# A change to a kernel

A Trainium2 kernel in raw Bass. Each change is traced through the code before it is run; then its result is given, and at the end why.

## The inputs

From the reference program:

~~~python
D_MODEL = 1024
BATCH = 1
SEQ = 512
DEPTH = 1
CHUNK = 64
EPS = 1e-6
A_HEADS = 8
A_KV_HEADS = 2
A_HEAD_DIM = 64
A_GROUP = A_HEADS // A_KV_HEADS
A_WINDOW = 128
A_WINDOW_CHUNKS = A_WINDOW // CHUNK
REL_BUCKETS = 32
REL_MAX_DIST = 128
B_HEADS = 4
B_KEY_DIM = 128
B_VAL_DIM = 128
B_CONV = 4
B_CONV_CH = 2 * B_HEADS * B_KEY_DIM + B_HEADS * B_VAL_DIM
MEM_LEN = 256
X_HEADS = 4
X_HEAD_DIM = 128
N_GROUPS = 4
EXPERTS_PER_GROUP = 8
N_EXPERTS = N_GROUPS * EXPERTS_PER_GROUP
TOP_K_IN_GROUP = 2
D_EXPERT = 256
IN_SIZES = (A_HEADS * A_HEAD_DIM, A_KV_HEADS * A_HEAD_DIM, A_KV_HEADS * A_HEAD_DIM,
            B_HEADS * B_KEY_DIM, B_HEADS * B_KEY_DIM, B_HEADS * B_VAL_DIM, B_HEADS * B_VAL_DIM,
            B_HEADS, B_HEADS, D_MODEL, D_MODEL)
IN_COLS = sum(IN_SIZES)
kernel_name = "hybrid_swa_gdn_hmoe_block"
~~~

The reference program's inputs, by name, type and shape:

~~~text
x: float32 [1, 512, 1024]
mem: float32 [1, 256, 1024]
rel_bias_table: float32 [32, 8]
norm_mix_g: float32 [1, 1024]
w_in: float32 [1, 1024, 4872]
a_sink: float32 [1, 8]
b_conv_w: float32 [1, 4, 1536]
b_A_log: float32 [1, 4]
b_dt_bias: float32 [1, 4]
b_norm_g: float32 [1, 128]
w_up_a: float32 [1, 512, 1024]
w_up_b: float32 [1, 512, 1024]
w_out: float32 [1, 1024, 1024]
norm_x_g: float32 [1, 1024]
norm_mem_g: float32 [1, 1024]
w_cq: float32 [1, 1024, 512]
w_ck: float32 [1, 1024, 512]
w_cv: float32 [1, 1024, 512]
w_co: float32 [1, 512, 1024]
norm_ffn_g: float32 [1, 1024]
w_group_router: float32 [1, 1024, 4]
b_group_router: float32 [1, 4]
w_expert_router: float32 [1, 1024, 32]
b_expert_router: float32 [1, 32]
w_exp_gate: float32 [1, 32, 1024, 256]
w_exp_up: float32 [1, 32, 1024, 256]
w_exp_down: float32 [1, 32, 256, 1024]
norm_final_g: float32 [1024]
~~~

## The kernel

This version passes the check below. Parts that the changes do not touch are left out, as marked.

~~~python
import itertools
from contextlib import ExitStack
import numpy as np
import concourse.bass as bass
from concourse import mybir
F32 = mybir.dt.float32
F32R = mybir.dt.float32r
I32 = mybir.dt.int32
ALU = mybir.AluOpType
ACT = mybir.ActivationFunctionType
AX = mybir.AxisListType.X
P = 128
T = 512
NT = T // P
D = 1024
KD = D // P
EPS = 1e-6
A_HEADS, A_DIM, WIN = 8, 64, 64
# ... lines 19 to 23 left out
NM = MEM // P
# ... lines 25 to 34 left out
LEVELS = [1, 2, 4, 8, 16, 32, 64]
BANKS = 8
TURN = 32
RING = 3
# ... lines 39 to 42 left out
DEEP = 3
LAG = 4
BIG = 1e30
C_AQ, C_AK, C_BQ, C_BZ, C_AB, C_GA, C_GB = 0, 512, 768, 2304, 2816, 2824, 3848
# ... lines 47 to 92 left out
def job_order():
    jobs = [("vec",)] + [("hT", "mix", t, q) for t in range(NT) for q in range(2)]
    jobs += [("z", 0, 0), ("z", 0, 1), ("conv", 0)]
    for i in range(1, 12):
# ... lines 97 to 99 left out
        if i >= 3 and i - 3 < 8:
            jobs.append(("ss", i - 3))
    jobs += [("ab_k",), ("z", 1, 0), ("ab",), ("z", 1, 1), ("gcum",)]
    jobs += [("ak",), ("av",)] + [("aq", j) for j in range(4)]
    def chunk_pair(a, b):
        out = []
        for kind in ("G", "kk", "qk", "tA", "tk", "tAT", "tv"):
            out += [(kind, a), (kind, b)]
# ... lines 108 to 112 left out
        for c in (a, b):
            out += [("u", c)] + [("o1", c)] * (c > 0) + [("S", c)] * (c < NT - 1) + [("o2", c)]
        return out
    delta = chunk_pair(0, 1) + chunk_pair(2, 3)
    pieces = [("gp", f, kk) if kk < KD - 1 else ("ga", f) for f in range(8) for kk in range(KD)]
    for job in delta:
        jobs.append(job)
        for _ in range(pieces_after(job)):
            jobs += pieces[:1]
            pieces = pieces[1:]
# ... lines 123 to 137 stand in the diff
    tail = [("xv", 0), ("xp", 2), ("xv", 1), ("co", 0), ("xp", 3), ("xv", 2), ("T", 0), ("co", 1), ("rt", 0),
            ("xv", 3), ("T", 1), ("co", 2), ("rt", 1), ("pos", 0), ("T", 2)]
    for stage, t in tail:
        if stage in ("xv", "rt", "pos"):
            jobs.append((stage, t))
        else:
            jobs += [("hT", "ffn", t, q) if stage == "T" else (stage, t, q) for q in range(2)]
# ... lines 145 to 158 stand in the diff
    k = job[0]
    if k == "conv":
        return [("w_in", C_BQ + 256 * (job[1] // 2))]
    if k == "z":
        return [("w_in", C_BZ + 256 * job[1])]
    if k == "aq":
        return [("w_in", C_AQ + 128 * (job[1] // 2))]
    if k in ("ak", "av"):
        return [("w_in", C_AK)]
    if k in ("gp", "ga"):
        return [("w_in", C_GA + 256 * (job[1] // 2))]
    if k == "gb":
# ... lines 171 to 178 stand in the diff
        return [("cv", 256 * job[1])]
    if k == "cq":
        return [("cq", 256 * (job[1] // 2))]
    if k == "co":
        return [("co", 512 * job[2])]
    return []
def program(nc, x, mem, rel_bias_table, norm_mix_g, w_in, a_sink, b_conv_w, b_A_log, b_dt_bias, b_norm_g,
            w_up_a, w_up_b, w_out, norm_x_g, norm_mem_g, w_cq, w_ck, w_cv, w_co, norm_ffn_g,
            w_group_router, b_group_router, w_expert_router, b_expert_router,
            w_exp_gate, w_exp_up, w_exp_down, norm_final_g, consts, dest_ids, pad_list, out):
    jobs = job_order()
    at = {job: n for n, job in enumerate(jobs)}
    nth = {}
    for who in ("act", "dve"):
        for n, job in enumerate(j for j in jobs if emptied_by(j) == who):
            nth[job] = n + 1
    xmax_count, xsum_count, sums_after, count = {}, {}, {}, 0
    for hp in range(2):
        for t in range(NT):
            job = ("xs", t, hp)
            xmax_count[job] = count = count + 1
            sums_after[job] = [("xs", t - 1, hp)] * (t > 0) + [job] * (t == NT - 1)
# ... lines 201 to 203 left out
    for job in jobs:
# ... lines 205 to 208 left out
    place = {c: n for n, c in enumerate(chunks)}
    first_use = {}
    for job in jobs:
        for c in chunks_of(job):
            first_use.setdefault(c, job)
# ... lines 214 to 220 stand in the diff
        split_at[said.get(c) or first_use[split_chunks[m - 1]]] = m
    def before_part(m):
        return split_chunks[m - 2] if m >= 2 else None
    bank_index, before_in_bank, held, turn_no = {}, {}, {}, 0
    for n, job in enumerate(jobs):
# ... lines 226 to 231 stand in the diff
        before_in_bank[job] = held.get(bank_index[job])
        held[bank_index[job]] = job
    bias_rows = nc.dram_tensor("bias_rows", (A_HEADS, WIN, BIAS_W), F32, kind="Internal").ap()
    h_rows = nc.dram_tensor("h_rows", (T, D), F32, kind="Internal").ap()
    slot_dest = nc.dram_tensor("slot_dest", (SLOTS, 1), I32, kind="Internal").ap()
    y_half = nc.dram_tensor("y_half", (2 * 2 * T, D // 2), F32, kind="Internal").ap()
    with ExitStack() as ctx:
# ... lines 239 to 243 left out
        xres = sb("xres", [P, NT, D])
        with nc.sbuf_tensor("y_hi", [P, KD, T], F32R) as y_hi:
            pass
        hT = sb("hT", [P, KD, T])
        rows = sb("rows", [P, 2, D])
# ... lines 249 to 257 left out
        with nc.sbuf_tensor("arena", [P, arena_words], F32) as arena:
# ... lines 259 to 307 left out
        cv = arena[:, 15360:16384].rearrange("p (m c) -> p m c", m=NM)
        hT_flat = hT[:, :, :].rearrange("p k t -> p (k t)")
        x_row = [hT_flat[:, D * t:D * t + D] for t in range(NT)]
# ... lines 311 to 331 left out
        squares, var, rstd, newton = cut(20), cut(32), cut(32), cut(32)
# ... lines 333 to 349 left out
        before = cut(160, "p (t e) -> p t e", t=NT + 1)
# ... lines 351 to 375 left out
        lead_in, lead_hi, diag_ready = sem("lead_in"), sem("lead_hi"), sem("diag_ready")
        mem_in = sem("mem_in")
        gains_in = sem("gains_in")
        chunk_in = [sem(f"chunk_in{i}") for i in range(RING)]
        w_hi, w_lo = sem("w_hi"), sem("w_lo")
        h_hi_ready = {k: sem("h_hi_" + k) for k in ("mix", "x", "y", "m", "ox")}
        h_lo_ready = {k: sem("h_lo_" + k) for k in ("mix", "x", "y", "m")}
# ... lines 383 to 385 left out
        squared = sem("squared")
        rstd_ready = sem("rstd_ready")
        rows_ready = sem("rows_ready")
# ... lines 389 to 440 left out
            def after(ins, s=own):
                ins.then_inc(s, 1)
                eng.wait_ge(s, count(s))
# ... lines 444 to 447 left out
        def job_done(eng, job):
            eng.wait_ge(done, at[job] + 1)
        def job_empty(eng, job):
            eng.wait_ge(emptied[emptied_by(job)], nth[job])
        def chunk(c):
            return ring[:, place[c] % RING, :]
# ... lines 454 to 467 left out
        def landed(c):
# ... lines 469 to 481 left out
        def zs_of(job):
            _, n, tp = job
# ... lines 484 to 489 left out
        NORM_TILES = {"mix": 0, "mem": NT, "x": NT + NM}
        HALF = P // 2
# ... lines 492 to 495 left out
        first = [
# ... lines 497 to 501 left out
        small = [
# ... lines 503 to 505 left out
            (w_ab[:, :, 0:8], w_in[0, :, C_AB:C_AB + 8].rearrange("(k p) c -> p k c", p=P)),
# ... lines 507 to 514 left out
        FIRST, SMALL, LATE = 16 * len(first), 16 * len(small), 16 * len(late)
# ... lines 516 to 520 left out
                with eng.Fori(0, EXPERTS, 1) as e:
                    yield r, e, r * EXPERTS + e - EXPERTS
        block = ctx.enter_context(nc.Block())
        def chunk_source(c, lo):
# ... lines 525 to 531 stand in the diff
            w = arena[:, b * EW:(b + 1) * EW] if b < UNROLL - 1 else ring[:, :, :].rearrange("p r w -> p (r w)")
            return [w[:, 0:KD * FE].rearrange("p (k f) -> p k f", k=KD),
                    w[:, KD * FE:2 * KD * FE].rearrange("p (k f) -> p k f", k=KD),
                    w[:, 2 * KD * FE:EW].rearrange("p (k n) -> p k n", k=2)]
        def expert_sources(e):
            pick = bass.ds(e, 1) if not isinstance(e, int) else slice(e, e + 1)
# ... lines 538 to 541 left out
        def _(sp):
            for t in range(NT):
                sp.dma_start(xres[:, t, :], x[0, t * P:(t + 1) * P, :]).then_inc(x_in[t], 16)
            def load_part(b, i):
                sp.dma_start(expert_parts(b)[i], expert_sources(b)[i]).then_inc(w_loaded[b], 16)
            for n, c in enumerate(chunks):
                if n >= RING:
                    chunk_free(sp, chunks[n - RING])
                if n == 0:
                    lead_dst, lead_src = chunk(c).rearrange("p (k c) -> p k c", k=KD), w_in[0, :, c[1]:c[1] + 256].rearrange("(k p) c -> p k c", p=P)
                    sp.dma_start(lead_dst[:, 0:4], lead_src[:, 0:4]).then_inc(lead_in, 16)
                for v, j in itertools.product(range(2), range(2)) if interleaved(c) else []:
                    dst = chunk(c).rearrange("p (k j v c) -> p k j v c", j=2, v=2, c=HALF)[:, :, j, v, :]
# ... lines 555 to 561 stand in the diff
                if n == RING - 1:
                    for dst, src in small:
                        sp.dma_start(dst, src).then_inc(small_in, 16)
                if n == RING + 1:
                    for dst, src in late:
                        sp.dma_start(dst, src).then_inc(late_in, 16)
                if n == place[("w_in", C_GB + 768)]:
                    job_done(sp, ("o2", NT - 1))
                    sp.dma_start(mem_rows, mem[0].rearrange("(t p) d -> p t d", p=P)).then_inc(mem_in, 16)
                if n == place[("ub", 512)]:
# ... lines 572 to 578 stand in the diff
                if n == place[("co", 0)]:
                    job_done(sp, ("ck", 1))
                    for i in range(3):
                        load_part(1, i)
            job_done(sp, ("cq", X_HEADS - 1))
# ... lines 584 to 588 left out
            job_done(sp, ("xs", NT - 1, 1))
            load_part(2, 0)
            job_done(sp, ("xv", NT - 1))
            load_part(2, 1)
            job_done(sp, ("co", NT - 1, 1))
# ... lines 594 to 613 left out
            with sp.If(most > CAP):
                sp.wait_ge(down_done, EXPERTS)
                sp.wait_ge(listed, 16 * 2 * NT)
                for r, e, n in rounds(sp):
                    sp.wait_ge(more_down, n + 1)
                    for lo in (0, CAP):
                        sp.dma_start(y_all[lo:lo + CAP, :], slot_dest.rearrange("(s e) o -> s (e o)", e=EXPERTS)[bass.ds(r * CAP, CAP), :]).then_inc(more_idx_in, 16)
                    for part, src in zip(expert_parts(UNROLL - 1), expert_sources(e)):
                        sp.dma_start(part, src).then_inc(more_w, 16)
# ... lines 623 to 629 left out
            for t in range(NT):
                sp.wait_ge(*((early_fin, t + 1) if t < 2 else (fin_ready, t - 1)))
                sp.dma_start(out[0, t * P:(t + 1) * P, :], xres[:, t, :]).then_inc(out_done, 16)
            sp.wait_ge(out_done, 16 * NT)
        @block.gpsimd
        def _(pool):
            after, _, _, _ = steps(pool, step["pool"])
            after(pool.memset(w_ab[:, :, 8:32], 0.0), ab_clear)
            after(pool.memset(neg_half, -0.5))
            def low_part(m):
# ... lines 640 to 642 left out
                pool.wait_ge(chunk_in[place[c] % RING], landed(c))
                pool.wait_ge(w_hi, m + 1)
                low, full, high = [by_row(tile)[:, :, split_columns(c)] for tile in (low_of_chunk(c), chunk(c), high_of_chunk(c).bitcast(F32))]
                after(pool.tensor_tensor(low, full, high, ALU.subtract), w_lo)
            def low_of_hT(phase, t):
                pool.wait_ge(h_hi_ready[phase], 2 * t + 2)
# ... lines 649 to 651 left out
            for half, ready in enumerate((lead_hi, w_hi)):
                s = slice(half * CHUNK_W // 2, (half + 1) * CHUNK_W // 2)
                pool.wait_ge(ready, 1)
# ... lines 655 to 658 left out
            for job in jobs:
# ... lines 660 to 662 left out
                if job == ("z", 0, 0):
                    pool.wait_ge(squared, NT)
# ... lines 665 to 696 left out
                if k == "xs":
                    _, t, hp = job
# ... lines 699 to 701 left out
                if k == "co" and c == 1:
                    n = 10 + job[1]
                    v, y, y2 = var[:, n:n + 1], rstd[:, n:n + 1], newton[:, n:n + 1]
                    pool.wait_ge(squared, n + 1)
# ... lines 706 to 711 left out
                if k == "rt":
# ... lines 713 to 719 left out
                    pool.dma_start(h_rows[c * P:(c + 1) * P, :], x_row[c]).then_inc(hrow_out[c % 2], 16)
# ... lines 721 to 727 left out
            def gather(i, b):
                if not isinstance(i, int) or i * UNROLL + b >= DEEP:
                    pool.wait_ge(turned, i * UNROLL + (b + 1 - DEEP))
                pool.tensor_copy(idx[b][0:CAP, :], column(idx_all, slice(0, CAP), i, b)).then_inc(idx_set, 1)
# ... lines 732 to 739 left out
            def put(i, b):
                e1 = i * UNROLL + (b + 1)
                pool.tensor_copy(y_idx[b], column(y_all, slice(0, P), i, b)).then_inc(put_set, 1)
# ... lines 743 to 796 left out
        def _(pe):
            def chunk_here(c):
                pe.wait_ge(chunk_in[place[c] % RING], landed(c))
# ... lines 800 to 803 left out
            def split_sums(o, pairs, count=None, place=0):
                count = count or len(pairs)
                for n, ((l_hi, l_lo), (r_hi, r_lo)) in enumerate(pairs, place):
                    pe.matmul(o, l_hi, r_hi, start=(n == 0), stop=False)
                    pe.matmul(o, l_hi, r_lo, start=False, stop=False)
                    ins = pe.matmul(o, l_lo, r_hi, start=False, stop=(n == count - 1))
                return ins
            def w_parts(c, kk, lo, n, k=KD):
                start = kk * (CHUNK_W // k) + lo
                return [part[:, start:start + n] for part in (high_of_chunk(c), low_of_chunk(c))]
            def y_parts(kk):
                return y_hi[:, kk, :], y_lo[:, kk, :]
            def h_parts(kk, columns=slice(0, T)):
                return h_hi[:, kk, columns], h_lo[:, kk, columns]
            def wide(c, k=KD):
                return chunk(c).rearrange("p (k c) -> p k c", k=k)
            def emit(job):
                k, o = job[0], bank_of(job)
                oh4 = o.rearrange("p (h l) -> p h l", h=4)
                for c in chunks_of(job) if job != ("z", 0, 0) else []:
                    if split(job):
                        pe.wait_ge(w_hi, part_of[c] + 1)
# ... lines 826 to 828 left out
                c0 = chunks_of(job)[0] if chunks_of(job) else None
# ... lines 830 to 835 left out
                if k == "hT":
                    _, phase, t, q = job
# ... lines 838 to 847 left out
                    else:
                        pe.wait_ge(rows_ready, NORM_TILES[phase] - NT + t + 1)
                    for j in range(4):
                        source = mem_rows[:, t] if phase == "mem" else rows[:, t % 2]
# ... lines 852 to 878 left out
                if job == ("z", 0, 0):
                    pe.wait_ge(w_hi, 1)
                    for t in range(2):
                        to, tok = o[:, 256 * t:256 * t + 256], slice(t * P, (t + 1) * P)
                        pe.wait_ge(h_hi_ready["mix"], 2 * t + 2)
                        for h_of, w_of in ((h_hi, 0), (h_hi, 1), (h_lo, 0)):
                            if h_of is h_lo:
                                pe.wait_ge(h_lo_ready["mix"], t + 1)
# ... lines 887 to 893 left out
                if k == "z":
                    if job == ("z", 0, 1):
                        pe.wait_ge(h_hi_ready["mix"], 2 * NT)
                        pe.wait_ge(h_lo_ready["mix"], NT)
# ... lines 898 to 910 left out
                if k == "sc":
                    _, t, g = job
# ... lines 913 to 916 left out
                    first = t * P - WIN if t else 0
# ... lines 918 to 926 left out
                if k == "pt":
                    _, t, g = job
# ... lines 929 to 949 left out
                if k in ("G", "kk", "qk", "tA", "tk", "tAT", "tv", "w", "u", "o1", "o2", "S", "ty", "P", "PX"):
# ... lines 951 to 982 left out
                    for h in range(B_HEADS):
                        pairs = {
# ... lines 985 to 992 left out
                            "o2": lambda: [(w["aqk"][:, h], u_sb[:, h])],
                            "S": lambda: [(w["kd"][:, h], u_sb[:, h])],
                        }
                        turn = {"tA": lambda: w["x"][:, h], "tAT": lambda: w["a"][:, h], "tk": lambda: qkv[:, 4 + h, tok],
                                "tv": lambda: qkv[:, 8 + h, tok], "ty": lambda: zs[:, c, h]}
                        if k in turn:
                            ins = pe.transpose(oh4[:, h], turn[k](), ident)
# ... lines 1000 to 1002 left out
                if k in ("ua", "ub"):
                    f = job[1]
                    if f == 0:
                        for sems in (h_hi_ready, h_lo_ready):
# ... lines 1007 to 1022 stand in the diff
                        ins = sums(o[:, MEM * i:MEM * i + MEM], [(wide(chunks_of(job)[0])[:, kk, P * i:P * i + P], memT[:, kk, :]) for kk in range(KD)])
                    return ins
                if k == "cv":
                    job_empty(pe, ("hT", "mem", NM - 1, 1))
                    for m in range(NM):
                        ins = sums(o[:, 256 * m:256 * m + 256], [(memT[:, kk, m * P:(m + 1) * P], wide(c0)[:, kk, :]) for kk in range(KD)])
                    return ins
                if k == "cq":
                    h = job[1]
                    pe.wait_ge(h_hi_ready["x"], 2 * NT)
                    pe.wait_ge(h_lo_ready["x"], NT)
                    pe.wait_ge(pool_lo_ready["x"], NT)
                    return split_sums(o, [(w_parts(c0, kk, P * (h % 2), P), h_parts(kk)) for kk in range(KD)])
                if k == "xs":
                    _, t, hp = job
                    job_empty(pe, ("cq", 2 * hp + 1))
                    job_empty(pe, ("ck", hp))
# ... lines 1040 to 1043 left out
                if k == "xp":
                    _, t, hp = job
# ... lines 1046 to 1056 left out
                if k == "co":
                    _, t, n = job
# ... lines 1059 to 1061 left out
                if k == "rt":
                    t = job[1]
                    job_empty(pe, ("hT", "ffn", t, 1))
# ... lines 1065 to 1075 left out
                if k == "ls":
                    for t in range(NT):
                        pe.wait_ge(list_ready, t + 1)
                        pe.wait_ge(dest_ready, t + 1)
                        for j in range(2):
                            for lo in (0, CAP):
                                ins = pe.matmul(o[lo:lo + CAP, 0:EXPERTS], at_slot[j][:, t, :], dest_of[j][:, t, :],
                                                start=(t == 0 and j == 0), stop=(t == NT - 1 and j == 1), skip_group_check=True)
                    return ins
                if k == "most":
                    pe.wait_ge(before_ready, NT)
# ... lines 1087 to 1093 stand in the diff
                emit(job if job[0] != "sc" else ("sc", job[1], job[2] - 2)).then_inc(done, 1)
            for job in held.values():
                job_empty(pe, job)
            def turn(b, s):
                pe.sem_inc(turning, 1)
                for kk in range(KD):
                    src = xg[:, b % DEEP, :].rearrange("p (d k) -> p k d", k=KD)[:, kk, :]
                    ins = pe.transpose(bank[:, 0, CAP * kk:CAP * kk + CAP], src, ident[0:CAP, 0:CAP])
                ins.then_inc(s, 1)
            def turn_rows(i, b):
                pe.wait_ge(gathered[b], 16 * i + 16)
                turn(b, turned)
            def gate_up(b, x, s):
                gate, up, _ = expert_parts(b)
                for kk in range(KD):
                    for half in range(2):
                        for n, w in enumerate((gate, up)):
                            ins = pe.matmul(bank[CAP * half:CAP * half + CAP, 1, P * n:P * n + P], xgT[:, x, kk, :],
                                            w[:, kk, P * half:P * half + P], start=(kk == 0 and n == 0), stop=(kk == KD - 1),
# ... lines 1113 to 1139 left out
            with pe.If(most > CAP):
                pe.sem_inc(more_down, 1)
                pe.wait_ge(y_sb, EXPERTS + 2)
                for r, e, n in rounds(pe):
                    pe.wait_ge(more_gathered, n * 16 + 16)
                    turn(0, more_turned)
# ... lines 1146 to 1154 left out
        def _(act):
            after, _, _, _ = steps(act, step["act"])
            def copy(o, i, s, scale=1.0):
                after(nc.scalar.activation(o, i, ACT.Copy, scale=scale), s)
            for dst, src in first:
                act.dma_start(dst, src).then_inc(first_in, 16)
            def high_part(m):
                c = split_chunks[m]
                parts_free(act, m)
                act.wait_ge(chunk_in[place[c] % RING], landed(c))
                copy(*(by_row(tile)[:, :, split_columns(c)] for tile in (high_of_chunk(c), chunk(c))), w_hi)
            def high_of_hT(phase, t):
# ... lines 1167 to 1199 stand in the diff
                oh4 = o.rearrange("p (h l) -> p h l", h=4)
                c = job[-1]
                if job in split_at:
                    high_part(split_at[job])
                mine = emptied_by(job) == "act"
                if mine:
                    job_done(act, job)
                e = emptied["act"]
                if k == "o2":
                    act.wait_ge(o_raw, c + 1)
                    for h in range(B_HEADS):
                        n = 4 * c + h
                        after(nc.scalar.activation(oh4[:, h], o_sb[c][:, h], ACT.Square, accum_out=o_stat[:, n:n + 1]), e if h == 3 else step["act"])
# ... lines 1213 to 1215 left out
                if job == ("conv", 8):
                    act.wait_ge(bias_out, 16)
                    act.wait_ge(bias_clear, 1)
                    for lo in (0, WIN):
                        src = bass.AP(tensor=bias_rows.tensor, offset=bias_rows.offset + WIN - 1,
                                      ap=[[BIAS_W - 1, WIN], [WIN * BIAS_W, A_HEADS], [1, 2 * WIN]])
                        act.dma_start(bias[lo:lo + WIN, :, lo:lo + 2 * WIN], src).then_inc(bias_in, 16)
# ... lines 1223 to 1259 left out
                if k == "sc" and c == 3:
# ... lines 1261 to 1263 left out
                    for h in range(A_HEADS):
                        after(nc.scalar.activation(s[:, h], s[:, h], ACT.Exp, bias=stat[:, 8 + h:9 + h], accum_out=sums8[:, h:h + 1]))
                    after(nc.scalar.activation(stat[:, 0:8], stat[:, 0:8], ACT.Exp), p_exp)
                if k == "pt":
# ... lines 1268 to 1270 left out
                    else:
                        copy(pt_prev[HALF:P, 4 * (g - 2):4 * (g - 2) + 4, :], oh4[HALF:P], e)
                if k == "pv":
# ... lines 1274 to 1279 left out
                if k == "w":
                    copy(work["w"][:, c % 2], oh4, e, scale=-1.0)
                if k == "u":
# ... lines 1283 to 1289 stand in the diff
                        job_done(act, ("hT", "mem", NM - 1, 1))
                    copy(y_hi[:, 4 * n:4 * n + 4, :], y, h_hi_ready["y"])
                if k == "ua":
                    act.wait_ge(merged_ready, c + 1)
                    copy(h_hi[:, c, :], gate_a[:, c, :], h_hi_ready["m"])
# ... lines 1295 to 1307 stand in the diff
                    _, t, hp = job
                    act.wait_ge(xmax_ready, xmax_count[job])
                    if t == 0 and hp == 0:
                        act.wait_ge(h_lo_ready["x"], NT)
                        act.wait_ge(pool_lo_ready["x"], NT)
                    for i in range(2):
                        h, so = 2 * hp + i, 16 * t
                        ins = nc.scalar.activation(prob[t][:, h, :], o[:, MEM * i:MEM * i + MEM], ACT.Exp, bias=xstat[:, so + 4 + h:so + 5 + h],
                                                   accum_out=xstat[:, so + 8 + h:so + 9 + h])
                        after(ins, e if i else step["act"])
                if k == "xp":
                    if job[1] >= 2 and c == 0:
                        job_done(act, ("xv", job[1] - 2))
                    copy(probT[job[1] % 2][:, 2 * c:2 * c + 2, :, :].rearrange("p h m t -> p (h m) t"), oh4, e)
                if k == "xv":
                    job_done(act, job)
                    copy(h_hi[:, 0:4, c * P:(c + 1) * P], oh4, h_hi_ready["ox"])
                if k == "co" and c == 1:
                    t = job[1]
                    job_empty(act, job)
                    after(nc.scalar.activation(x_row[t], xres[:, t, :], ACT.Square, accum_out=squares[:, 10 + t:11 + t]), squared)
                if job[:2] == ("hT", "ffn"):
                    _, _, t, q = job
# ... lines 1331 to 1341 left out
            def act_experts(i, count):
                for b in range(count):
                    e1, y = i * UNROLL + b + 1, b % DEEP
                    act.wait_ge(gu_done, e1)
                    nc.scalar.activation(gate_th, bank[:, 1, 0:P], ACT.Tanh, scale=0.5).then_inc(gth_ready, 1)
# ... lines 1347 to 1349 left out
                    nc.scalar.activation(ysb[:, y, :], bank[:, 4 + b % 2, :], ACT.Copy).then_inc(y_sb, 1)
# ... lines 1351 to 1357 left out
            with act.If(most > CAP):
# ... lines 1359 to 1361 left out
                for r, e, n in rounds(act):
                    act.wait_ge(more_gu, n + 1)
                    nc.scalar.activation(gate_th, bank[:, 1, 0:P], ACT.Tanh, scale=0.5).then_inc(more_gth, 1)
                    act.wait_ge(more_down, n + 2)
                    nc.scalar.activation(ysb[:, 0, :], bank[:, 4, :], ACT.Copy).then_inc(more_y, 1)
# ... lines 1367 to 1376 left out
        def _(dve):
            after, mark, tell, counted = steps(dve, step["dve"])
            tt, ts, stt = nc.vector.tensor_tensor, nc.vector.tensor_scalar, nc.vector.scalar_tensor_tensor
# ... lines 1380 to 1388 left out
            def rms(base, n, s=None):
                dve.wait_ge(squared, base + n)
# ... lines 1391 to 1402 left out
            def silu(i):
                dve.wait_ge(th_ready, i + 1)
                after(stt(out=qkv[:, i, :], in0=conv_th[:, i % 2, :], scalar=1.0, in1=conv_y[:, i % 2, :], op0=ALU.add, op1=ALU.mult), silu_ready)
            def low_of_hT(phase, t):
                dve.wait_ge(h_hi_ready[phase], 2 * t + 1)
                s = (slice(0, P), slice(0, 4), slice(t * P, (t + 1) * P))
                after(tt(h_lo[s], hT[s], h_hi[s].bitcast(F32), ALU.subtract), h_lo_ready[phase])
            for job in jobs:
# ... lines 1411 to 1418 left out
                if job == ("gb", 1):
                    job_empty(dve, ("o2", NT - 1))
# ... lines 1421 to 1424 left out
                    rsqrt(o_scale, o_stat, 16)
                    after(tt(o_scale, o_scale, s_q, ALU.mult))
                    for ch, h in itertools.product(range(NT), range(B_HEADS)):
# ... lines 1428 to 1434 stand in the diff
                if k == "vec":
                    after(nc.vector.tensor_copy(cols, o[:, 0:4 * KD + 48]), e)
                    dve.wait_ge(e, 1)
# ... lines 1438 to 1440 left out
                if k == "hT" and mine:
                    _, phase, t, q = job
                    dst = (memT if phase == "mem" else hT)[:, 4 * q:4 * q + 4, t * P:(t + 1) * P]
                    after(tt(dst, oh4, gcol[phase][:, 4 * q:4 * q + 4].rearrange("p (h o) -> p h o", o=1).to_broadcast([P, 4, P]), ALU.mult), e)
                    if phase != "mem":
                        if t and q == 1:
                            low_of_hT(phase, t - 1)
                        if t == NT - 1 and q == 1:
                            low_of_hT(phase, t)
                if k == "conv":
                    y = conv_y[:, c % 2, :]
                    after(ts(y, o, tap(c, 0), None, ALU.mult))
                    for s in range(1, 4):
                        ins = stt(out=y[:, s:T], in0=o[:, 0:T - s], scalar=tap(c, s), in1=y[:, s:T], op0=ALU.mult, op1=ALU.add)
# ... lines 1455 to 1504 left out
                if k == "sc":
                    _, t, g = job
# ... lines 1507 to 1527 left out
                if k in ("kk", "qk"):
                    b, dst, dec = c % 2, *(("x", "a") if k == "kk" else ("aqk", "e"))
# ... lines 1530 to 1546 left out
                if k in ("P", "PX"):
                    b, width = job[1] % 2, LEVELS[job[2]]
# ... lines 1549 to 1568 left out
                if k == "o2":
                    job_done(dve, job)
# ... lines 1571 to 1581 left out
                if k in ("ua", "ub"):
                    job_empty(dve, ("g" + k[1], c))
                    g = (gate_a if k == "ua" else gate_b)[:, c, :]
                    after(stt(out=g, in0=g, scalar=1.0, in1=o, op0=ALU.add, op1=ALU.mult), e)
                    if k == "ua":
                        dve.wait_ge(e, nth[job])
                        dve.wait_ge(e, nth[("ub", c)])
                        after(tt(g, g, gate_b[:, c, :], ALU.add), merged_ready)
                        for kk in [c - 1] * (c > 0) + [c] * (c == KD - 1):
# ... lines 1591 to 1604 stand in the diff
                if k == "xv":
                    dve.wait_ge(h_hi_ready["ox"], c + 1)
                    s = (slice(0, P), slice(0, 4), slice(c * P, (c + 1) * P))
                    after(tt(h_lo[s], oh4, h_hi[s].bitcast(F32), ALU.subtract), e)
                if k == "cv":
                    after(nc.vector.tensor_copy(cv[:, :, 256 * c:256 * c + 256], o.rearrange("p (m c) -> p m c", m=NM)), e)
                if k == "ck":
                    after(nc.vector.tensor_copy(ckT[:, 2 * c:2 * c + 2, :], o.rearrange("p (h m) -> p h m", h=2)), e)
                if job == ("cv", 0):
                    dve.wait_ge(late_in, LATE)
                    after(tt(w_rt[:, :, :], w_rt[:, :, :], gcol["ffn"].rearrange("p (k o) -> p k o", o=1).to_broadcast([P, KD, 36]), ALU.mult), w_rt_ready)
                if k == "gb" and c == 6:
                    rms(NORM_TILES["mem"], NM, rstd_ready)
                if k == "xs":
                    _, t, hp = job
                    job_done(dve, job)
                    after(nc.vector.tensor_reduce(xstat[:, 16 * t + 4 + 2 * hp:16 * t + 6 + 2 * hp], o.rearrange("p (h m) -> p h m", h=2), AX, ALU.max, negate=True), xmax_ready)
                    for summed in sums_after[job]:
# ... lines 1623 to 1625 left out
                if k == "co":
                    _, t, n = job
                    xs = xres[:, t, 512 * n:512 * n + 512]
                    after(tt(xs, xs, o, ALU.add), e)
                if k == "rt":
# ... lines 1631 to 1633 left out
                    job_done(dve, job)
                    r = rstd[:, 10 + c:11 + c]
                    after(stt(out=l_g[:, c, 0:GROUPS], in0=o[:, 0:GROUPS], scalar=r, in1=b_grp, op0=ALU.mult, op1=ALU.add))
                    after(stt(out=l_e[:, c, :], in0=o[:, GROUPS:36], scalar=r, in1=b_exp, op0=ALU.mult, op1=ALU.add))
# ... lines 1638 to 1736 left out
~~~

## The check

Each version is built for the chip and then run in the instruction-level simulator with its race detector on. The run must end, and the outputs must be finite and agree with the reference within bounds. A version can fail by a data race, a semaphore race, a deadlock, NaN or inf, wrong values, a read of memory that it has not written, or a refusal by the build. The simulator fills memory that was never written with NaN and refuses most reads of bytes that still belong to an earlier tile.

## Change 1, to the kernel above

~~~diff
--- before.py
+++ after.py
@@ -123,15 +123,16 @@
     jobs += pieces
     sc = [[("sc", t, 0), ("sc", t, 2), ("sc", t, 1), ("sc", t, 3)] for t in range(NT)]
     pt = [[("pt", t, g) for g in range(4 if t else 2)] for t in range(NT)]
-    jobs += sc[0] + [("gb", 0)] + sc[1] + [("gb", 1), ("gb", 2)] + [("ty", c) for c in range(NT)] + pt[0] + sc[2] + [("gb", 3), ("pv", 0)]
-    jobs += pt[1] + sc[3] + [("gb", 4), ("pv", 1)] + pt[2] + [("gb", 5), ("pv", 2)] + pt[3] + [("gb", 6), ("pv", 3), ("gb", 7)]
+    jobs += sc[0] + [("gb", 0)] + sc[1] + [("gb", 1), ("gb", 2)] + pt[0] + sc[2] + [("gb", 3), ("pv", 0)]
+    jobs += pt[1] + sc[3] + [("gb", 4)] + [("ty", c) for c in range(NT)] + [("pv", 1)] + pt[2] + [("gb", 5), ("pv", 2), ("gb", 6)]
+    jobs += pt[3] + [("gb", 7), ("pv", 3)]
     jobs += [("hT", "mem", t, q) for t in range(NM) for q in range(2)]
     jobs += [("cv", 0), ("cv", 1)]
     for half in range(2):
         jobs += [(k, f) for k in ("ub", "ua") for f in range(4 * half, 4 * half + 4)]
-    jobs += [("wo", q, tp) for q in range(4) for tp in range(2)]
+    jobs += [(k, n, t) for n in range(2) for k in ("wp", "wo") for t in range(NT)]
     turn = [[("hT", "x", t, q) for q in range(2)] for t in range(NT)]
-    jobs += [("ck", 0)] + turn[0] + turn[1] + turn[2] + turn[3] + [("ck", 1)]
+    jobs += turn[0] + turn[1] + [("ck", 0)] + turn[2] + turn[3] + [("ck", 1)]
     for hp in range(2):
         jobs += [("cq", 2 * hp)] + [("xp", t, 0) for t in range(2)] * hp + [("cq", 2 * hp + 1)] + [("xs", t, hp) for t in range(NT)]
     jobs += [("xp", 0, 1), ("xp", 1, 1)]
@@ -145,14 +146,15 @@
     jobs += [("co", 3, 0), ("rt", 2), ("pos", 1), ("co", 3, 1), ("pos", 2), ("hT", "ffn", 3, 0), ("hT", "ffn", 3, 1), ("rt", 3), ("pos", 3)]
     jobs += [("ls",), ("most",)]
     return jobs
+PARTIAL = ("gp", "wp")
 SOFTMAX_AT = {("gb", 1): 0, ("sc", 2, 0): 1, ("sc", 3, 0): 2, ("gb", 5): 3}
 ON_ACT = {"o2", "tAT", "w", "u", "ty", "ga", "gb", "pt", "pv", "aq", "ak", "av", "cq", "xs", "xp"}
 def split(job):
-    return job[0] in ("conv", "z", "ak", "aq", "gp", "ga", "gb", "ua", "ub", "wo", "cq", "co")
+    return job[0] in ("conv", "z", "ak", "aq", "gp", "ga", "gb", "ua", "ub", "wp", "wo", "cq", "co")
 def low_in_place(c):
     return c[0] in ("ua", "ub") or c == ("wo", 0) or (c[0] == "w_in" and (c[1] < C_BQ or c[1] >= C_GA))
 def emptied_by(job):
-    if job[0] == "gp":
+    if job[0] in PARTIAL:
         return None
     return "act" if job[0] in ON_ACT or job[:2] == ("hT", "ffn") else "dve"
 def chunks_of(job):
@@ -171,8 +173,8 @@
         return [("w_in", C_GB + 256 * (job[1] // 2))]
     if k in ("ua", "ub"):
         return [(k, 512 * (job[1] // 4))]
-    if k == "wo":
-        return [("wo", 256 * job[1])]
+    if k in ("wp", "wo"):
+        return [("wo", 2 * job[1] + (k == "wo"))]
     if k == "ck":
         return [("ck", 256 * job[1])]
     if k == "cv":
@@ -214,7 +216,7 @@
     split_chunks = [c for c in chunks if split(first_use[c])]
     part_of = {c: m for m, c in enumerate(split_chunks)}
     split_at = {}
-    said = {("ub", 0): ("cv", 0), ("co", 512): ("xv", 0)}
+    said = {("w_in", C_GB + 256): ("o2", NT - 1), ("ub", 0): ("cv", 0), ("co", 512): ("xv", 0)}
     for n, job in enumerate((("P", 0, 1), ("PX", 0, 5), ("P", 2, 1), ("PX", 2, 5))):
         said["w_in", C_GA + 256 * (n + 1)] = job
     for m, c in enumerate(split_chunks[1:], 1):
@@ -226,6 +228,8 @@
         gates = at["gp", 0, 0] <= n <= at["ga", 7]
         if job[0] in ("gp", "ga"):
             bank_index[job] = BANKS - 1
+        elif job[0] == "wo":
+            bank_index[job] = bank_index["wp", job[1], job[2]]
         else:
             turn_no = (turn_no + 1) % (BANKS - 1 if gates else BANKS)
             bank_index[job] = turn_no
@@ -525,7 +529,10 @@
             kind, c0 = c
             if kind == "ua":
                 return w_up_a[0, 4 * lo:4 * lo + 256, c0:c0 + 512].rearrange("(k p) c -> p k c", p=HALF)
-            w, width = {"w_in": (w_in, 256), "ub": (w_up_b, 512), "wo": (w_out, 256), "ck": (w_ck, 256),
+            if kind == "wo":
+                rows_of, columns_of = slice(512 * (c0 % 2), 512 * (c0 % 2) + 512), slice(512 * (c0 // 2), 512 * (c0 // 2) + 512)
+                return w_out[0, rows_of, columns_of].rearrange("(k p) c -> p k c", p=P)[lo:lo + HALF]
+            w, width = {"w_in": (w_in, 256), "ub": (w_up_b, 512), "ck": (w_ck, 256),
                         "cv": (w_cv, 256), "cq": (w_cq, 256), "co": (w_co, 512)}[kind]
             return w[0, :, c0:c0 + width].rearrange("(k p) c -> p k c", p=P)[lo:lo + HALF]
         def expert_parts(b):
@@ -555,7 +562,7 @@
                     src = w_in[0, :, c[1] + 256 * v + HALF * j:c[1] + 256 * v + HALF * j + HALF].rearrange("(k p) c -> p k c", p=P)
                     sp.dma_start(dst, src).then_inc(chunk_in[n % RING], 16)
                 for lo in (0, HALF) if not interleaved(c) else []:
-                    dst, src = chunk(c)[lo:lo + HALF, :].rearrange("p (k c) -> p k c", k=4 if c[0] in ("ua", "ub", "co") else 8), chunk_source(c, lo)
+                    dst, src = chunk(c)[lo:lo + HALF, :].rearrange("p (k c) -> p k c", k=4 if c[0] in ("ua", "ub", "wo", "co") else 8), chunk_source(c, lo)
                     if n == 0:
                         dst, src = dst[:, 4:KD], src[:, 4:KD]
                     sp.dma_start(dst, src).then_inc(chunk_in[n % RING], 16)
@@ -572,7 +579,7 @@
                     job_done(sp, ("pt", NT - 1, 3))
                     for t in range(NT):
                         sp.dma_start(xres[:, t, :], x[0, t * P:(t + 1) * P, :]).then_inc(x_in[t], 16)
-                if n == place[("wo", 768)]:
+                if n == place[("wo", 3)]:
                     sp.wait_ge(merged_ready, KD)
                     for i in range(3):
                         load_part(0, i)
@@ -1007,16 +1014,12 @@
                             pe.wait_ge(sems["y"], 1 if k == "ub" else 2)
                     off, first = P * (f % 4), 0 if k == "ua" else 4
                     return split_sums(o, [(w_parts(c0, kk, off, P, 4), y_parts(first + kk)) for kk in range(4)])
-                if k == "wo":
-                    _, q, tp = job
-                    for i in range(2):
-                        t = 2 * tp + i
-                        def merged_parts(kk):
-                            if (q, tp, i) == (0, 0, 0):
-                                pe.wait_ge(h_lo_ready["m"], kk + 1)
-                            return h_parts(kk, slice(t * P, (t + 1) * P))
-                        ins = split_sums(o[:, 256 * i:256 * i + 256], ((merged_parts(kk), w_parts(c0, kk, 0, 256)) for kk in range(KD)), KD)
-                    return ins
+                if k in ("wp", "wo"):
+                    _, n, t = job
+                    first = 4 if k == "wo" else 0
+                    if n == 0 and t == 0:
+                        pe.wait_ge(h_lo_ready["m"], first + 4)
+                    return split_sums(o, [(h_parts(first + kk, slice(t * P, (t + 1) * P)), w_parts(c0, kk, 0, 512, 4)) for kk in range(4)], KD, first)
                 if k == "ck":
                     job_empty(pe, ("hT", "mem", NM - 1, 1))
                     for i in range(2):
@@ -1087,7 +1090,7 @@
                     return sums(o[:, 0:EXPERTS], [(const(K_ONES), before[:, NT, :])])
                 raise AssertionError(job)
             for n, job in enumerate(jobs):
-                if before_in_bank[job] and before_in_bank[job][0] != "gp":
+                if before_in_bank[job] and before_in_bank[job][0] not in PARTIAL:
                     job_empty(pe, before_in_bank[job])
                 if job[0] == "sc" and job[2] < 2:
                     continue
@@ -1167,33 +1170,31 @@
                 for q in range(2):
                     job_empty(act, ("hT", phase, t, q))
                     copy(h_hi[:, 4 * q:4 * q + 4, t * P:(t + 1) * P], hT[:, 4 * q:4 * q + 4, t * P:(t + 1) * P], h_hi_ready[phase])
+            def scaled_rows(phase, t, source):
+                base = NORM_TILES[phase]
+                act.wait_ge(rstd_ready, {"mem": 1, "x": 2 + t // 2}[phase])
+                if t >= 2:
+                    job_done(act, ("hT", phase, t - 2, 1))
+                dst = rows[:, t % 2, :] if phase != "mem" else source
+                after(nc.scalar.activation(dst, source, ACT.Copy, scale=rstd[:, base + t:base + t + 1]), rows_ready)
             def norm_rows(phase, tiles, source):
                 base = NORM_TILES[phase]
-                for t in range(tiles) if phase != "x" else []:
+                for t in range(tiles):
                     dst = rows[:, t % 2, :] if phase != "mem" else o_flat
                     if phase == "mix":
                         act.wait_ge(x_in[t], 16)
                     after(nc.scalar.activation(dst, source(t), ACT.Square, accum_out=squares[:, base + t:base + t + 1]), squared)
                 if phase == "mix":
                     lead = chunk(split_chunks[0])
-                    for half, (landed, n, ready) in enumerate(((lead_in, 16, lead_hi), (chunk_in[0], 32, w_hi))):
+                    for half, (landed_on, n, ready) in enumerate(((lead_in, 16, lead_hi), (chunk_in[0], 32, w_hi))):
                         s = slice(half * CHUNK_W // 2, (half + 1) * CHUNK_W // 2)
-                        act.wait_ge(landed, n)
+                        act.wait_ge(landed_on, n)
                         copy(w_high[:, 0, s], lead[:, s], ready)
                     for t in range(tiles):
                         high_of_hT(phase, t)
                     return
                 for t in range(tiles):
-                    act.wait_ge(rstd_ready, {"mem": 1, "x": 2 + t // 2}[phase])
-                    if t >= 2:
-                        job_done(act, ("hT", phase, t - 2, 1))
-                    dst = rows[:, t % 2, :] if phase != "mem" else source(t)
-                    after(nc.scalar.activation(dst, source(t), ACT.Copy, scale=rstd[:, base + t:base + t + 1]), rows_ready)
-                    if phase != "mem" and t >= 2:
-                        high_of_hT(phase, t - 2)
-                if phase != "mem":
-                    high_of_hT(phase, tiles - 2)
-                    high_of_hT(phase, tiles - 1)
+                    scaled_rows(phase, t, source(t))
             norm_rows("mix", NT, lambda t: xres[:, t, :])
             for n, job in enumerate(jobs):
                 k, o = job[0], bank_of(job)
@@ -1283,7 +1284,7 @@
                     copy(u_sb[:, :, :], oh4, e)
                 if k == "ty":
                     copy(ybT[:, :, c * P:(c + 1) * P], oh4, e)
-                if job in (("gb", 4), ("cv", 0)):
+                if job in (("gb", 6), ("cv", 0)):
                     n, y, need = (0, yaT, ("pv", NT - 1)) if k == "cv" else (1, ybT, ("ty", NT - 1))
                     job_empty(act, need)
                     if n == 0:
@@ -1295,13 +1296,19 @@
                 if job == ("gb", 5):
                     act.wait_ge(mem_in, 16)
                     norm_rows("mem", NM, lambda t: mem_rows[:, t])
-                if k == "wo" and job[1] == 3:
+                if k == "wo" and job[1] == 1:
+                    base = NORM_TILES["x"]
+                    if c == 2:
+                        scaled_rows("x", 0, xres[:, 0, :])
                     job_empty(act, job)
-                    for t in (2 * c, 2 * c + 1):
-                        base = NORM_TILES["x"]
-                        after(nc.scalar.activation(rows[:, t % 2, :], xres[:, t, :], ACT.Square, accum_out=squares[:, base + t:base + t + 1]), squared)
-                    if c == 1:
-                        norm_rows("x", NT, lambda t: xres[:, t, :])
+                    after(nc.scalar.activation(x_row[c], xres[:, c, :], ACT.Square, accum_out=squares[:, base + c:base + c + 1]), squared)
+                    if c == 2:
+                        scaled_rows("x", 1, xres[:, 1, :])
+                    for t in (2, 3) if c == 3 else ():
+                        scaled_rows("x", t, xres[:, t, :])
+                        high_of_hT("x", t - 2)
+                    for t in (2, 3) if c == 3 else ():
+                        high_of_hT("x", t)
                 if k == "cq":
                     copy(cqT[:, c, :], o, e, scale=float(P) ** -0.5)
                 if k == "xs":
@@ -1428,7 +1435,7 @@
                         n = 4 * ch + h
                         ins = stt(out=zs[:, ch, h], in0=o_sb[ch][:, h], scalar=o_scale[:, n:n + 1], in1=zs[:, ch, h], op0=ALU.mult, op1=ALU.mult)
                         mark(ins) if h < 3 else after(ins, y_ready)
-                if job == ("wo", 3, 1):
+                if job == ("wo", 1, 2):
                     rms(NORM_TILES["x"], 2, rstd_ready)
                 if mine and k != "rt":
                     job_done(dve, job)
@@ -1591,14 +1598,14 @@
                             dve.wait_ge(h_hi_ready["m"], kk + 1)
                             after(tt(h_lo[:, kk, :], gate_a[:, kk, :], h_hi[:, kk, :].bitcast(F32), ALU.subtract), h_lo_ready["m"])
                 if k == "wo":
-                    _, q, tp = job
-                    xs = xres[:, 2 * tp:2 * tp + 2, 256 * q:256 * q + 256]
-                    for t in (2 * tp, 2 * tp + 1) if q == 0 else ():
+                    _, n, t = job
+                    if n == 0:
                         dve.wait_ge(x_in[t], 32)
-                    after(stt(out=xs, in0=o.rearrange("p (t c) -> p t c", t=2), scalar=0.5, in1=xs, op0=ALU.mult, op1=ALU.add), e)
-                    if (q, tp) == (3, 1):
+                    xs = xres[:, t, 512 * n:512 * n + 512]
+                    after(stt(out=xs, in0=o, scalar=0.5, in1=xs, op0=ALU.mult, op1=ALU.add), e)
+                    if (n, t) == (1, 3):
                         rms(NORM_TILES["x"] + 2, 2, rstd_ready)
-                if job in (("gb", 4), ("cv", 0)):
+                if job in (("gb", 6), ("cv", 0)):
                     n, y = (0, yaT) if k == "cv" else (1, ybT)
                     dve.wait_ge(h_hi_ready["y"], 2 - n)
                     after(tt(y_lo[:, 4 * n:4 * n + 4, :], y, y_hi[:, 4 * n:4 * n + 4, :].bitcast(F32), ALU.subtract), h_lo_ready["y"])
~~~

### Trace

1. Hunks in diff order.
 - Job order: `ty` moves from after `gb 2` to after `gb 4`, and `pt[3]` goes after `gb 6`. `wo` splits into `wp`/`wo` over `(n, t)`. `ck 0` moves after `turn[1]`.
 - `PARTIAL`, `split`, `emptied_by`, `chunks_of`: `wp` is never emptied. Chunks become `("wo", 0..3)`.
 - `said`: the high part of chunk `C_GB + 256` is made at `("o2", 3)`.
 - Banks: `wo(n, t)` takes the bank of `wp(n, t)`.
 - `chunk_source` and the SP view: 512 x 512 blocks, k = 4. The expert slot 0 load moves to `place[("wo", 3)]`.
 - PE: a half sum per job, and waits on `h_lo_ready["m"]` of 4 and 8. The bank wait skips `PARTIAL`.
 - ACT: `scaled_rows` is factored out, and a local is renamed to `landed_on`. The `y_hi` copy goes from `gb 4` to `gb 6`. The x norm runs per tile, with squares written to `x_row[c]`.
 - DVE: `rms` for x is at `wo(1,2)` and `wo(1,3)`, `xres` is updated per tile, and `y_lo` goes from `gb 4` to `gb 6`.

2. Weight blocks. Chunk 0 is rows 0:512, columns 0:512. Chunk 1 is rows 512:1024, columns 0:512. Chunks 2 and 3 are the same rows at columns 512:1024. `wp(0,t)` reads chunk 0 with `h_parts(0..3)` and `wo(0,t)` reads chunk 1 with `h_parts(4..7)`. `w_parts(c0, kk, 0, 512, 4)` starts at 512·kk, and the destination is `[64, 4, 512]` per half. Shapes and rows agree.

3. Accumulation. Does the group survive across jobs? `split_sums(..., KD, first)` numbers `wp` 0..3 and `wo` 4..7, so `start` is true only at 0 and `stop` only at 7. The Trainium skill's PSUM page says that a first matmul clears the bits of its own bank. The four `wp` jobs hold four different banks, and nothing else takes a bank before the matching `wo`. The output is 512 fp32, one bank. `before_in_bank[wo]` is the `wp`, which the `PARTIAL` test skips. Closed.

4. `h_lo_ready["m"]`. At `ua 4` the DVE writes kk = 3, count 4. At `ua 7` it writes kk = 6 and 7, count 8. `wp(0,0)` waits for 4 and `wo(0,0)` for 8; later jobs follow on the in-order PE. Closed.

5. x norm. Is the scratch `x_row[c]` in `hT` free? `y_hi` has the place of `hT`, and its last readers are the `ua` matmuls, earlier on PE than `wo(1,c)`, which `job_empty` covers. Counts: mix 4, mem 2, then x makes 7 to 10. `rms(6, 2)` at `wo(1,2)` waits for 8, supplied by squares c = 0 and 1. `scaled_rows("x", 0)` waits for `rstd_ready` 2, supplied there. `rms(8, 2)` waits for 10, so DVE writes `hT` for x only after the last scratch write. `rows[:, 0]` is rewritten only after `job_done(("hT","x",0,1))`. This closes.

6. Expert slot 0. `chunk_free` for chunk `wo 0` may now follow only `wp(0,3)`, which needs 4 low parts where the old one needed 8. Does `arena[:, 0:EW]` cover `gate_a`, whose tile 7 may still be read? The arena layout is left out, so this stays open.

7. High part at `("o2", 3)`. With two parts, it waits on the use of `C_GA + 768`, that is, up to `ga 7`. Whether `ga 6` precedes `o2 3` depends on `pieces_after`, which is left out. Open, with no finding from it.

8. The move to `gb 6`. The printed order is `gb 4`, the four `ty`, `pv 1`, `pt[2]`, `gb 5`, `pv 2`, `gb 6`. ACT and DVE both walk `jobs` in this order.
 - ACT at `gb 5`: `act.wait_ge(mem_in, 16)`, then `norm_rows("mem", NM, ...)`. It does two squares, bringing `squared` to 6, and then calls `scaled_rows("mem", 0, ...)`. That begins with `act.wait_ge(rstd_ready, {"mem": 1, ...}[phase])`, so ACT needs `rstd_ready` >= 1.
 - ACT at `gb 6`, later in its stream: `job_empty(act, ("ty", 3))`, then `copy(y_hi[:, 4 * n:4 * n + 4, :], y, h_hi_ready["y"])` with n = 1. This is the first increment of that semaphore; the other one printed is at `cv 0`.

9. Who raises `rstd_ready` to 1? The printed increments are `rms(NORM_TILES["mem"], NM, rstd_ready)` under `if k == "gb" and c == 6`, and the two x calls. The waits 1, 2 and 3 for mem, x tiles 0/1 and x tiles 2/3 match exactly these three, so no earlier mix increment fits. The first is at DVE's `gb 6`.

10. What precedes it in DVE's `gb 6` body? The block `if job in (("gb", 6), ("cv", 0))` stands above the `xv`, `cv` and `ck` blocks, and those stand above the mem `rms`. For `gb 6`, n = 1, so it issues `dve.wait_ge(h_hi_ready["y"], 2 - n)`, a wait for 1.

11. Can anything break it? ACT at `gb 5` waits for `rstd_ready` 1, which DVE issues only after its wait for `h_hi_ready["y"]` 1. ACT increments that one only in `gb 6`, after it leaves `gb 5`. Neither wait is conditional. In the old order the copy and `y_lo` were both at `gb 4`. ACT had then raised `h_hi_ready["y"]` before blocking at `gb 5`, and DVE reached the mem `rms` at `gb 6` freely. The move removes that order, so a two-engine cycle exists on every schedule.

12. Does the run reach this point? The moved `ty` jobs need `y_ready`, which DVE gives at `gb 1`. `pv 1`, `pt[2]` and `gb 5` keep their relative order. The x-phase and `wo` changes all lie beyond `gb 6`. Even if step 7 failed earlier, that would also be a hang.

13. Weighing. The cycle between ACT in `gb 5` and DVE in `gb 6` is certain and comes before the unresolved arena question of step 6. The forecast is that ACT and DVE wait for each other for ever, and PE and SP stall behind them.

Verdict before the run: it deadlocks (chance of passing: 3 in 100).

### Result

The version deadlocked.

~~~text
DeadlockException: Deadlock detected!
simulate(): machine quiescent with 8 timeline(s) still parked — deadlock:
  Core 0: ACT waits for DVE, DVE waits for ACT.
  The program has branches, so an instruction said to be still to come may never run.
  Core 0: ACT is stuck at I-5476 (Activation, kernel.py:1179): rstd_ready (Sem132) is 0 and must be >= 1. DVE I-6904 (TensorScalarPtr, kernel.py:1395) would add 1, but comes 13 instructions after I-6879, where DVE is stuck; 2 more instructions would add to it.
  Core 0: DVE is stuck at I-6879 (TensorTensor, kernel.py:1611): h_hi_y (Sem119) is 0 and must be >= 1. ACT I-5488 (Activation, kernel.py:1161) would add 1, but comes 8 instructions after I-5476, where ACT is stuck; 1 more instruction would add to it.
  Core 0: PE is stuck at I-3262 (EventSemaphore, just before kernel.py:954): emptied_act (Sem129) is 51 and must be >= 57. ACT I-5482 (Activation, kernel.py:1161) would add 1, but comes 4 instructions after I-5476, where ACT is stuck; 35 more instructions would add to it.
  Core 0: PL is stuck at I-588 (TensorTensor, kernel.py:653): w_hi (Sem115) is 19 and must be >= 20. ACT I-5510 (Activation, kernel.py:1161) would add 1, but comes 22 instructions after I-5476, where ACT is stuck; 11 more instructions would add to it.
  Core 0: SP is stuck at I-142 (DMACopy, kernel.py:568): done (Sem128) is 245 and must be >= 251. PE I-3266 (Matmult, kernel.py:954) would add 1, but comes 4 instructions after I-3262, where PE is stuck; 98 more instructions would add to i
~~~

## Trying a fix

Step 11 found this cycle. ACT is stuck on `rstd_ready` 0, needing 1, and DVE on `h_hi_y` 0, needing 1. A repair must supply the mem `rms` before that DVE wait; `gb 5`, where ACT produces its `squared` counts, does so and keeps the moved `y_hi` work.

~~~diff
--- before.py
+++ after.py
@@ -1621,5 +1621,5 @@
                     dve.wait_ge(late_in, LATE)
                     after(tt(w_rt[:, :, :], w_rt[:, :, :], gcol["ffn"].rearrange("p (k o) -> p k o", o=1).to_broadcast([P, KD, 36]), ALU.mult), w_rt_ready)
-                if k == "gb" and c == 6:
+                if k == "gb" and c == 5:
                     rms(NORM_TILES["mem"], NM, rstd_ready)
                 if k == "xs":
~~~

At `gb 5` DVE waits only for `squared` 6, and ACT issues both mem squares before its `rstd_ready` wait. ACT then reaches `gb 6` and raises `h_hi_ready["y"]`. The order of the three `rstd_ready` increments stays the same. The main risk is a second fault hidden until now: the expert load behind `wo 3` may race with late reads of `gate_a`, depending on the omitted arena layout. Passing is still the likelier outcome. Chance of passing: 66 in 100.

The patched version passed the check.

The check found no deadlock, race or wrong value in the simulator; the patched version was not run on a chip. The patch cures the fault and keeps the whole change. It gives up some slack: DVE now waits for the mem squares at `gb 5`. The forecast's "DVE waits only for `squared` 6" rests on left-out lines: `SOFTMAX_AT` also names `("gb", 5)`, and the lines that use it are not printed. Placing the `rms` above the `y_lo` block at `gb 6` would also break the cycle. So the forecast's "must" is too strong in one respect: the `rms` need not precede the DVE wait if ACT makes its `y_hi` copy before its wait in `gb 5`, as it did in the earlier kernel.

## Why change 1 failed

The code gives the rule: each engine executes its own stream in order, so two engines deadlock when the increment that each needs lies behind the other's wait.

In the earlier kernel the `y_hi` copy stood at `gb 4`, before ACT's wait at `gb 5`.

A chip would hang too: the Trainium skill's hang page names unsatisfiable semaphore waits as a cause.

The trace in hindsight. The trace's forecast was right. Steps 8 to 11 decided it and hold: they quote both waits, find the first `rstd_ready` increment in DVE's `gb 6` body, and place it below the moved `y_lo` block. Steps 6 and 7 rested on left-out lines and were kept open. The failing run got past the high part of step 7, since ACT reached its `gb 5` body, which comes later in its stream. Step 6 was not reached there; the patched version has the same `wo` and arena loads and passed the check, so the simulator found no fault there.

To carry over. When a block with a wait is moved to a later job on two in-order engines, list what each engine now does before it. Check each moved increment as well as each moved wait: here the `y_hi` increment ended up behind ACT's wait for `rstd_ready`, while the `rms` that ends that wait stood behind DVE's wait for `h_hi_ready["y"]` in both versions. Follow each wait to its increment, and on to the waits in front of that increment, and see that the chain does not come back to where it began.
